# A change to a kernel

A Trainium2 kernel in Tile. Each change is traced through the code before it is run; then its result is given, and at the end why.

## The inputs

From the reference program:

~~~python
D_MODEL = 2048
BATCH = 1
SEQ = 256
DEPTH = 1
HEAD_DIM = 128
N_MEM = 256
GRID_W = 64
DIL_PAIRS = ((128, 1), (512, 4), (2048, 16))
A_HEADS_PER_GROUP = 2
A_HEADS = A_HEADS_PER_GROUP * len(DIL_PAIRS)
A_BLOCK = 64
B_Q_HEADS = 6
B_KV_HEADS = 2
B_QBLOCK = 128
ROPE_THETA = 10000.0
C_HEADS = 4
N_BRANCH = 3
REL_BUCKETS = 32
REL_MAX_DIST = 1024
D_FF = -(-8 * D_MODEL // (3 * 256)) * 256
EPS = 1e-6
NEG = -1e30
A_W = A_HEADS * HEAD_DIM
A_OUT_W = A_HEADS_PER_GROUP * HEAD_DIM
B_QW = B_Q_HEADS * HEAD_DIM
B_KVW = B_KV_HEADS * HEAD_DIM
C_W = C_HEADS * HEAD_DIM
IN_SPLITS = (A_W, A_W, A_W, B_QW, B_KVW, B_KVW, C_W, N_BRANCH * D_MODEL)
IN_W = sum(IN_SPLITS)
kernel_name = "hybrid_gated_dilated_gqa_mem_encoder"
_drawn_inputs = setup_inputs
def setup_inputs(seed: int = 0) -> dict:
    key = jax.random.key(seed)
    ks = jax.random.split(key, 24)
    f32 = jnp.float32
    def w(k, shape, fan_in):
        return jax.random.normal(k, shape, f32) * (fan_in ** -0.5)
    def gain(k, shape):
        return 1.0 + 0.05 * jax.random.normal(k, shape, f32)
    Dp = DEPTH
    return {
        "x": jax.random.normal(ks[0], (BATCH, SEQ, D_MODEL), f32),
        "mem": jax.random.normal(ks[1], (BATCH, N_MEM, D_MODEL), f32),
        "rel_bias": 0.5 * jax.random.normal(ks[2], (REL_BUCKETS, A_HEADS), f32),
        "g_mix": gain(ks[3], (Dp, D_MODEL)),
        "w_in": w(ks[4], (Dp, D_MODEL, IN_W), D_MODEL),
        "g_qa": gain(ks[5], (Dp, HEAD_DIM)),
        "g_ka": gain(ks[6], (Dp, HEAD_DIM)),
        "g_qb": gain(ks[7], (Dp, HEAD_DIM)),
        "g_kb": gain(ks[8], (Dp, HEAD_DIM)),
        "g_mem": gain(ks[9], (Dp, D_MODEL)),
        "w_mem_kv": w(ks[10], (Dp, D_MODEL, 2 * C_W), D_MODEL),
        "g_qc": gain(ks[11], (Dp, HEAD_DIM)),
        "g_kc": gain(ks[12], (Dp, HEAD_DIM)),
        "w_br_a": w(ks[13], (Dp, A_OUT_W, D_MODEL), A_OUT_W),
        "w_br_b": w(ks[14], (Dp, B_QW, D_MODEL), B_QW),
        "w_br_c": w(ks[15], (Dp, C_W, D_MODEL), C_W),
        "w_o": w(ks[16], (Dp, D_MODEL, D_MODEL), D_MODEL),
        "g_ffn": gain(ks[17], (Dp, D_MODEL)),
        "w_ffn_in": w(ks[18], (Dp, D_MODEL, 2 * D_FF), D_MODEL),
        "w_ffn_out": w(ks[19], (Dp, D_FF, D_MODEL), D_FF),
    }
def setup_inputs(seed=0):
    import zlib
    import numpy as np
    out = dict(_drawn_inputs(seed))
    spreads = {}
    factors = {'g_mix': 6.194,
     'g_qa': 8.0,
     'g_ka': 8.0,
     'g_qb': 8.0,
     'g_kb': 8.0,
     'g_mem': 8.0,
     'g_qc': 8.0,
     'g_kc': 8.0,
     'g_ffn': 8.0}
    for name, (base, spread) in spreads.items():
        noise = np.random.default_rng([zlib.crc32(name.encode()), seed]).standard_normal(out[name].shape)
        drawn = base * np.exp(spread * noise) if base else spread * noise
        out[name] = __import__('jax').numpy.asarray(drawn.astype(out[name].dtype))
    for name, factor in factors.items():
        out[name] = (out[name] * factor).astype(out[name].dtype)
    return out
~~~

## The kernel

This version passes the check below.

~~~python
import math
from contextlib import ExitStack
import numpy as np
import concourse.bass as bass
import concourse.tile as tile
from concourse import mybir
from concourse.masks import make_identity
from concourse._compat import with_exitstack
F32 = mybir.dt.float32
F32R = mybir.dt.float32r
I32 = mybir.dt.int32
AF = mybir.ActivationFunctionType
ALU = mybir.AluOpType
AX = mybir.AxisListType
P = 128
S = 256
T = S // P
D = 2048
KT = D // P
HD = 128
DFF = 5632
NC = 512
KF = DFF // P
PK = 2
AHEAD = 4
HEAD_GAINS = ("qa", "ka", "qb", "kb", "qc", "kc")
HEAD_LAG, SM_LAG, EVAC_LAG, PV_LAG = 5, 6, 3, 2
EPS = 1e-6
SCALE = 1.0 / math.sqrt(HD)
NEG = -1e30
A_HEADS, B_HEADS, B_KV, C_HEADS = 6, 6, 2, 4
DILS = ((64, 1), (64, 4), (64, 16))
BUCKETS, MAX_DIST = 32, 1024
GRID_W, THETA = 64, 10000.0
RELS = 2 * S - 1
_OFF = {"qa": 0, "ka": 6, "va": 12, "qb": 18, "kb": 24, "vb": 26, "qc": 28}
SLOTS = [(s[:2], int(s[2])) for s in """
    qc0 qc1 qc2 qc3  kb0 qb0 qb1 qb2  kb1 qb3 qb4 vb0  qb5 vb1 va0 va2
    ka0 ka2 ka4 qa0  qa2 qa4 ka1 ka3  ka5 qa1 qa3 qa5  va4 va1 va3 va5""".split()]
MEM_SLOTS = [("kc", _i) for _i in range(4)] + [("vc", _i) for _i in range(4)]
STEPS_GATE = [
    ("l0 l1 X0 X1 r0 W0 r1 W1 d4 P0 P1 d5 Y0 Y1 Q0 Q1 Z0 Z1 d6", "H0 D4 H1 D5 D6 D7", "d7"),
    ("l0 l1 X0 . . X1 r0 W0 r1 W1 P0 P1 . Y0 Q0 Q1 Y1", "Z0 Z1 H0 D4 H1 D5 D6 D7", "d4 d5 d6 d7"),
    ("l0 l1 X0 X1 . r0 W0 r1 W1 P0 P1 . Y0 Y1 . Q0 Q1 .", "Z0 Z1 D4 H0 D5 H1 D6 D7", "d4 d5 d6 d7")]
STEPS_O = ("l0 X0 . r0 W0 . P0 Y0 . Q0 .", "Z0 D2 H0 D3 d2 D6 d3 D7 D4 D5", "d6 d7 d4 d5")
STEPS_O2 = ("l0 X0 . r0 W0 . P0 Y0 . Q0 .", "Z0 D2 H0 D3 d2 D4 D5 d3 D6 D7", "d4 d5 d6 d7")
STEPS_FFN0 = ("l0 l1 X0 X1 . r0 W0 . r1 W1 . P0 P1 . Y0 Q0 Q1 Y1", "Z0 Z1 D6 H0 D7 H1 D4 D5", "d6 d7 d4 d5")
STEPS_FFN = ("l0 l1 X0 X1 . r0 W0 r1 W1 P0 P1 . Y0 Y1 . Q0 Q1 .", "Z0 Z1 D4 H0 D5 H1 D6 D7", "d4 d5 d6 d7")
STEPS_LAST = ("l0 l1 X0 X1 . r0 W0 . r1 W1 . P0 P1 . Y0 Q0 Q1 Y1", "Z0 Z1 H0 H1 D4 D5", "d4 d5")
STEPS_LAST2 = ("l0 l1 X0 X1 . r0 W0 r1 W1 P0 P1 . Y0 Q0 Q1 Y1", "Z0 Z1 D4 H0 D5 H1 d4 d5", "")
class InOrder:
    class _Engine:
        def __init__(self, owner, engine):
            self.owner, self.engine = owner, engine
        def __getattr__(self, name):
            op = getattr(self.engine, name)
            def issue(*args, **kw):
                ins = op(*args, **kw)
                if self.owner.on:
                    self.owner.tc.keep_in_program_order(ins)
                return ins
            return issue
    def __init__(self, tc):
        self.tc, self.on, self.before = tc, False, {}
        for name in ("tensor", "sync"):
            setattr(self, name, self._Engine(self, getattr(tc.nc, name)))
        for name in ("vector", "scalar", "gpsimd"):
            setattr(self, name, getattr(tc.nc, name))
    def follow(self, ins):
        if self.on:
            last = self.before.get(ins.ins.engine)
            if last is not None:
                self.tc.add_manual_dep(ins.ins, last, mybir.DependencyInfo(mybir.DependencyClass.NoSync,
                                                                           mybir.DependencyReason.DATA),
                                       reason="follow")
            self.before[ins.ins.engine] = ins.ins.name
@with_exitstack
def encoder_block(ctx: ExitStack, tc: tile.TileContext, a: dict, out: bass.AP):
    nc = InOrder(tc)
    const = ctx.enter_context(tc.tile_pool(name="const", bufs=1))
    small = ctx.enter_context(tc.tile_pool(name="small", bufs=4))
    wp = ctx.enter_context(tc.tile_pool(name="wp", bufs=4))
    rp = ctx.enter_context(tc.tile_pool(name="rp", bufs=6, side="right"))
    big = ctx.enter_context(tc.tile_pool(name="big", bufs=11, side="right"))
    mid = ctx.enter_context(tc.tile_pool(name="mid", bufs=5, side="right"))
    dram = ctx.enter_context(tc.tile_pool(name="dram", bufs=1, space=bass.MemoryType.DRAM))
    heads = ExitStack()
    early = heads.enter_context(tc.tile_pool(name="early", bufs=1))
    small.tile([P, 16], F32, name="fill", bufs=1)
    psum = ctx.enter_context(tc.tile_pool(name="psum", bufs=4, space=bass.MemoryType.PSUM))
    def s8(shape, name, dt=F32R, pool=None):
        return (pool or big).tile(shape, dt, name=name, tag="s8")
    def s4(shape, name, dt=F32):
        return mid.tile(shape, dt, name=name, tag="s4")
    def bank(name, tag="at"):
        return psum.tile([P, NC], F32, name=name, tag=tag, bufs=2 if tag in ("c1", "tp") else 4)
    def split(hi, lo, src, scale=None):
        if scale is None:
            nc.scalar.activation(hi, src, AF.Copy)
            nc.vector.tensor_sub(lo, src, hi.bitcast(F32))
        else:
            nc.scalar.activation(hi, src, AF.Copy, scale=scale)
            nc.vector.scalar_tensor_tensor(lo, src, scale, hi.bitcast(F32), op0=ALU.mult, op1=ALU.subtract)
    def rsqrt(v, shape):
        y = small.tile(shape, F32, name="rs_y")
        h = small.tile(shape, I32, name="rs_h")
        nc.follow(nc.vector.tensor_scalar(h, v.bitcast(I32), 1, None, op0=ALU.logical_shift_right))
        nc.follow(nc.vector.tensor_scalar(y.bitcast(I32), h, -1.0, float(0x5F3759DF), op0=ALU.mult, op1=ALU.add))
        for _ in range(3):
            t = small.tile(shape, F32, name="rs_t")
            y2 = small.tile(shape, F32, name="rs_y")
            nc.follow(nc.vector.scalar_tensor_tensor(t, y, -0.5, y, op0=ALU.mult, op1=ALU.mult))
            nc.follow(nc.vector.tensor_mul(t, t, v))
            nc.follow(nc.vector.scalar_tensor_tensor(y2, t, 1.5, y, op0=ALU.add, op1=ALU.mult))
            y = y2
        return y
    def row_scale(ss, r):
        v = small.tile([P, T], F32, name="rs_v")
        nc.follow(nc.vector.tensor_scalar(v, ss, 1.0 / D, EPS, op0=ALU.mult, op1=ALU.add))
        y = rsqrt(v, [P, T])
        nc.follow(nc.vector.tensor_copy(r[:, 0], y))
        nc.follow(nc.vector.tensor_mul(r[:, 1], y, y))
    side, now = [], [0]
    def advance(job):
        try:
            lag = next(job[1])
            job[0] = now[0] + (lag or 1)
            return lag is not None
        except StopIteration:
            side.remove(job)
            return True
    def start(steps):
        job = [0, steps]
        side.append(job)
        advance(job)
    def tick():
        now[0] += 1
        for job in list(side):
            if job[0] <= now[0] and advance(job):
                break
    def urgent(steps):
        while True:
            with tc.high_priority():
                try:
                    lag = next(steps)
                except StopIteration:
                    return
            yield lag
    def finish():
        while side:
            tick()
    spare = []
    free, place_of = [(rp, f"raw{i}") for i in range(7)], {}
    def release(raw):
        free.append(place_of.pop(id(raw))[1])
    def load(src, k0, nk, parts=1):
        place = free.pop(0)
        raw = place[0].tile([P, PK, NC], F32, name=place[1], bufs=1)
        place_of[id(raw)] = raw, place
        c = k0 % PK * NC
        for k in range(0, nk, nk // parts):
            n = nk // parts
            nc.sync.dma_start(out=raw[:, k:k + n].rearrange("p k n -> p (k n)"),
                              in_=src[k0 // PK][:, c + k * NC:c + (k + n) * NC])
        return raw
    made = [0]
    def product(src, lhs, nk, head=(), beside={}):
        made[0] += 1
        ps = [bank("mm", ("tp", "c1")[made[0] % 2]) for _ in range(T)]
        k0 = 0
        while k0 < nk:
            n = head[0] if head else min(PK, nk - k0)
            head = head[1:]
            if k0 in beside:
                start(beside[k0])
            lhs(k0)
            raw = load(src, k0, n)
            hi = wp.tile([P, PK, NC], F32R, name="whi", bufs=4)
            lo = wp.tile([P, PK, NC], F32R, name="wlo", bufs=4)
            split(hi[:, :n], lo[:, :n], raw[:, :n])
            release(raw)
            for i in range(n):
                k = k0 + i
                xh, xl = lhs(k)
                for t in range(T):
                    c = slice(t * P, (t + 1) * P)
                    nc.tensor.matmul(ps[t], lhsT=xh[:, c], rhs=hi[:, i], start=(k == 0), stop=False)
                    nc.tensor.matmul(ps[t], lhsT=xh[:, c], rhs=lo[:, i], start=False, stop=False)
                    nc.tensor.matmul(ps[t], lhsT=xl[:, c], rhs=hi[:, i], start=False, stop=(k == nk - 1))
                tick()
            k0 += n
        return ps
    def load_T(src, g, tag):
        tiles = [s8([P, 4, 2, S], tag) for _ in range(KT // 4)]
        raws, have = {}, set()
        def get(k, fetch=False):
            k0 = k // 2 * 2
            tl = tiles[k // 4]
            if k0 not in raws:
                raws[k0] = early.tile([P, 2, S], F32, name="rawT", bufs=4)
                nc.sync.dma_start(out=raws[k0], in_=src[k0 // 2].rearrange("p (k s) -> p k s", s=S))
            if not fetch and k0 not in have:
                have.add(k0)
                for i in range(k0, k0 + 2):
                    split(tl[:, i % 4, 0], tl[:, i % 4, 1], raws[k0][:, i - k0], g[:, i:i + 1])
            return tl[:, k % 4, 0], tl[:, k % 4, 1]
        get.tiles = tiles
        return get
    known = set()
    def row_sums(src, r, pace, name):
        ss = small.tile([P, T, 2], F32, name="rss", bufs=1)
        for t in range(T):
            for h in range(2):
                rows = s4([P, D // 2], "rows")
                nc.sync.dma_start(out=rows, in_=src[t * P:(t + 1) * P, h * (D // 2):(h + 1) * (D // 2)])
                yield pace
                nc.scalar.activation(rows, rows, AF.Square, accum_out=ss[:, t, h:h + 1])
        sr = small.tile([P, T], F32, name="ss", bufs=1)
        nc.vector.tensor_reduce(sr, ss, axis=AX.X, op=ALU.add)
        row_scale(sr, r)
        known.add(name)
    def transposed(src, dst, g=None, lag=1, also=None):
        full = None
        for h in range(2):
            if h:
                yield lag
            tp = bank("tp", "tp")
            for k in range(2):
                for t in range(T):
                    nc.tensor.transpose(tp[:, k * S + t * P:k * S + (t + 1) * P],
                                        src[t][:, (2 * h + k) * P:(2 * h + k + 1) * P], ident)
            if g is None:
                d = dst(2 * h, 2)
                split(d[0], d[1], tp.rearrange("p (k s) -> p k s", s=S))
            else:
                for k in range(2):
                    d = dst(2 * h + k, 1)
                    split(d[0], d[1], tp[:, k * S:(k + 1) * S], g(2 * h + k))
            if also is not None:
                if full is None:
                    full = s4([P, 2, 4, P], "ffull")
                to, of = full[:, :, 2 * h:2 * h + 2], tp.rearrange("p (k t s) -> p k t s", t=T, s=P)
                if g is None:
                    nc.scalar.activation(to, of, AF.Copy)
                else:
                    for k in range(2):
                        nc.scalar.activation(to[:, k], of[:, k], AF.Copy, scale=g(2 * h + k))
        if also is not None:
            token_sums(full, also)
    def token_sums(full, to):
        raw = s4([P, 2, 4, P], "fraw")
        nc.vector.tensor_sub(raw[:, :, :2], full[:, :, :2], full[:, :, 1::2])
        nc.vector.tensor_sub(raw[:, :, 2], raw[:, :, 1], full[:, :, 0])
        nc.vector.tensor_add(raw[:, :, 3], raw[:, :, 2], full[:, :, 2])
        split(to[:, :, 0], to[:, :, 1], raw)
    gT = const.tile([P, 3, KT], F32, name="gT")
    nc.scalar.dma_start(out=gT, in_=a["g_rows"])
    ident = const.tile([P, P], F32, name="ident")
    make_identity(tc.nc, ident)
    idle = bank("idle", "tp")
    for _ in range(11):
        nc.tensor.matmul(idle[:, :P], lhsT=ident, rhs=ident, start=True, stop=True)
    two = const.tile([P, 2], F32, name="two")
    nc.vector.memset(two[:, :1], 1.0)
    nc.scalar.activation(two[:, 1:], two[:, :1], AF.Copy)
    gh = early.tile([P, 6, HD], F32, name="gh")
    rope = early.tile([P, 2, T, HD // 2], F32, name="rope")
    turns = early.tile([P, 2, 2, T, HD], F32, name="turns")
    relb = const.tile([P, A_HEADS], F32, name="relb")
    def constants():
        v = a["g_heads"]
        nc.sync.dma_start(out=gh, in_=bass.AP(tensor=v.tensor, offset=v.offset, ap=[[0, P], [HD, 6], [1, HD]]))
        yield 1
        nc.sync.dma_start(out=rope, in_=a["rope"])
        nc.vector.memset(relb[:64], NEG)
        nc.sync.dma_start(out=relb[:BUCKETS], in_=a["rel_bias"])
        yield 4
        for i, name in enumerate(("qb", "kb")):
            g = gh[:, HEAD_GAINS.index(name)].rearrange("p (d c) -> p d c", c=2)
            for c in range(2):
                to = [turns[:, i, w].rearrange("p t (d c) -> p t d c", c=2)[:, :, :, c] for w in range(2)]
                of = [g[:, :, k].unsqueeze(1).broadcast_to([P, T, HD // 2]) for k in (c, 1 - c)]
                nc.vector.tensor_mul(to[0], rope[:, 0], of[0])
                nc.vector.scalar_tensor_tensor(to[1], rope[:, 1], 2.0 * c - 1.0, of[1], op0=ALU.mult, op1=ALU.mult)
    def hold(n, steps):
        yield n
        yield from steps
    def fetch(get, pace):
        for k in range(0, KT, 2):
            get(k)
            yield pace
    bias = []
    def biases():
        tiles = [s8([P, 3, T, S], f"bias{i}", F32) for i in range(2)]
        bias.extend(tiles)
        yield 4
        for g in range(3):
            oneh, ones = s4([P, NC], "oneh"), s4([P, NC], "ones", F32R)
            nc.sync.dma_start(out=oneh[:64], in_=a["onehot"][:, g])
            yield 3
            nc.scalar.activation(ones[:64], oneh[:64], AF.Copy)
            rep = small.tile([P, P], F32, name="rep", bufs=1)
            reps = small.tile([P, 2, P], F32R, name="reps", bufs=1)
            for i in range(2):
                nc.vector.tensor_copy(rep[:64, 64 * i:64 * i + 64],
                                      relb[:64, 2 * g + i:2 * g + i + 1].to_broadcast([64, 64]))
            ps = bank("bias_ps")
            split(reps[:64, 0], reps[:64, 1], rep[:64])
            for i in range(2):
                nc.tensor.matmul(ps, lhsT=reps[:64, i], rhs=ones[:64], start=(i == 0), stop=(i == 1))
            row = s4([P, RELS], "row")
            nc.scalar.activation(row, ps[:, :RELS], AF.Copy)
            flat = dram.tile([P, RELS], F32, name=f"flat{g}")
            nc.sync.dma_start(out=flat, in_=row)
            yield 2
            for i in range(2):
                for h in range(2):
                    nc.sync.dma_start(out=tiles[i][64 * h:64 * h + 64, g],
                                      in_=bass.AP(tensor=flat.tensor,
                                                  offset=flat.offset + 64 * i * RELS + S - 1 - P * (T - 1) - 64 * h,
                                                  ap=[[RELS - 1, 64], [P, T], [1, S]]))
            yield 1
    count, more = [0], []
    def halves(*srcs):
        count[0] += 1
        pool, n = (more[0], 1) if more and count[0] % 5 == 0 else (wp, 4)
        hi = pool.tile([P, PK, NC], F32R, name="whi", bufs=n)
        lo = pool.tile([P, PK, NC], F32R, name="wlo", bufs=n)
        n = 0
        for v in srcs:
            v = v.unsqueeze(1) if len(v.shape) == 2 else v
            o = slice(n, n + v.shape[1])
            nc.follow(nc.scalar.activation(hi[:, o], v, AF.Copy))
            due.append((lo[:, o], v, hi[:, o].bitcast(F32)))
            n += v.shape[1]
        return hi, lo
    due, last_kind = [], [""]
    def low(n):
        while len(due) > n:
            nc.follow(nc.vector.tensor_sub(*due.pop(0)))
    def pair(src, lhs, lists, done, doubles=(), forms=None, operand=None, fresh="", early=False):
        lists = [l.split() for l in lists]
        order = sum(lists, [])
        nd, wholes = len(doubles), {c: sum(o[0] == c for o in order) for c in "dD"}
        left = {"Y": 2 * nd + 2 * wholes["d"], "X": 6 * nd, "V": 2 * nd + 2 * wholes["d"],
                "W": 4 * nd + 2 * wholes["D"], "Q": 2 * wholes["D"]}
        if not early:
            left["X"] += left.pop("V")
        ends = "YV" if early else "YX", "WQ"
        stops = {"X": [left["X"] - n * nd for n in (2, 4, 6)], "W": [left["W"] - 2 * nd]}
        ps, raws, seen, ended = {}, {}, {}, set()
        tags = "at", "c1" if more else "tp"
        def new(b):
            ps[b] = bank("mm" + b, tags[b in "WQ"])
            return ps[b]
        def mul(b, st, hi, lo):
            first = b not in ps
            to = new(b) if first else ps[b]
            left[b] -= 1
            stop = left[b] == 0 or nd > 0 and left[b] in stops.get(b, ())
            for i, (x, w) in enumerate(((st[0], hi), (st[0], lo), (st[1], hi))):
                nc.tensor.matmul(to, lhsT=x, rhs=w, start=first and i == 0, stop=stop and i == 2,
                                 skip_group_check=nd > 0)
        def at(k, t):
            h, l = lhs(k)
            return h[:, t * P:(t + 1) * P], l[:, t * P:(t + 1) * P]
        def ending():
            for c, (a, b) in enumerate(ends):
                if left[a] == left[b] == 0 and c not in ended:
                    ended.add(c)
                    with tc.high_priority():
                        done(c, [ps[a], ps[b]])
        def whole(u, c):
            def ready():
                last_kind[0] = ""
                if operand and c == 0:
                    operand(2 * u, True)
                parts = 2 if operand and u + c == 0 else 1
                raw = load((src(u, c),), 0, PK, parts)
                if operand and c == 0:
                    operand(2 * u)
                elif operand and 2 * u + 2 < KT:
                    operand(2 * u + 2, True)
                hi, lo = halves(*(raw[:, k] for k in range(PK)) if parts == 2 else (raw,))
                release(raw)
                def products():
                    for t in range(T):
                        for k in range(2):
                            mul(ends[c][t], at(2 * u + k, t), hi[:, k], lo[:, k])
                    ending()
                return products
            return ready
        def begin(m):
            j = doubles[m][0]
            t1 = load((src(j, 1),), 0, PK)
            raws[m] = {"b11": load((src(j, 0),), 0, PK), "t": t1}
            nc.gpsimd.dma_start(out=t1.rearrange("p k n -> p (k n)"), in_=src(j, 0), accum_op=ALU.add)
        def begin2(m):
            j = doubles[m][1]
            raws[m].update({"b22": load((src(j, 1),), 0, PK), "b21": load((src(j, 0),), 0, PK)})
        def wake(b, hi):
            if b in fresh:
                nc.tensor.matmul(ps[b], lhsT=hi[:, 0, :P], rhs=hi[:, 0], start=True, stop=True)
        def phase_end(kind, hi):
            seen[kind] = seen.get(kind, 0) + 1
            if seen[kind] < nd:
                return
            with tc.high_priority():
                if early and kind == "Q":
                    u = s4([P, NC], "u")
                    nc.follow(nc.scalar.activation(u, ps["X"], AF.Copy))
                    nc.follow(nc.vector.tensor_add(ps["V"], ps["V"], u))
                elif kind == "X":
                    new("Y")
                    wake("Y", hi)
                    nc.follow(nc.scalar.activation(ps["Y"], ps["X"], AF.Copy))
                elif kind == "W":
                    raws["m5"] = s4([P, NC], "m5")
                    nc.follow(nc.scalar.activation(raws["m5"], ps["W"], AF.Copy))
                elif kind == "P":
                    nc.follow(nc.vector.tensor_sub(ps["W"], raws["m5"], ps["X"]))
                if kind == "Q":
                    new("Q")
                    wake("Q", hi)
                    nc.follow(nc.vector.tensor_sub(ps["Q"], raws["m5"], ps["X"]))
        def seventh(kind, m):
            of = {"X": "b11", "W": "t", "Y": "b21", "P": "t", "Z": "b22", "Q": "b11", "H": "b21"}[kind]
            bk = {"P": "X", "Q": "X", "H": ends[0][1], "Z": "W"}.get(kind, kind)
            needs = {"Y": "X", "P": "X", "Z": "P", "Q": "P", "H": "Q"}
            def ready():
                r = raws[m]
                raw = r[of]
                if kind in "PQH" and last_kind[0] == {"P": "W", "Q": "X", "H": "Y"}[kind] + str(m):
                    low(0)
                last_kind[0] = kind + str(m)
                if kind == "P":
                    nc.follow(nc.vector.tensor_add(raw, raw, r["b22"]))
                elif kind == "Q":
                    nc.follow(nc.vector.tensor_sub(raw, r["t"], raw))
                elif kind == "H":
                    nc.follow(nc.vector.tensor_add(raw, r["t"], raw))
                hi, lo = halves(raw)
                for n in {"Q": ["b11"], "Z": ["b22"], "H": ["t", "b21"]}.get(kind, ()):
                    release(r.pop(n))
                def products():
                    assert kind not in needs or seen.get(needs[kind], 0) == nd, (kind, seen)
                    assert kind != "Z" or seen["W"] == nd
                    for i in range(2):
                        j, jj = (2 * v + i for v in doubles[m])
                        st = {"X": lambda: at(j, 0), "Y": lambda: at(jj, 0), "H": lambda: at(jj, 1),
                              "W": lambda: forms(m, i, 0), "P": lambda: forms(m, i, 1),
                              "Z": lambda: forms(m, i, 2), "Q": lambda: forms(m, i, 3)}[kind]()
                        mul(bk, st, hi[:, i], lo[:, i])
                    phase_end(kind, hi)
                    ending()
                return products
            return ready
        def step(o):
            if o == ".":
                return None
            kind, n = o[0], int(o[1:])
            if kind in "dD":
                return whole(n, "dD".index(kind))
            if kind in "lr":
                return lambda: (begin if kind == "l" else begin2)(n)
            return seventh(kind, n)
        return [[step(o) for o in l] for l in lists]
    def run(pairs, ahead):
        nc.on = True
        def steps():
            tail = []
            for front, back, end in pairs:
                for s in front:
                    if s is not None:
                        yield s
                    elif tail:
                        yield tail.pop(0)
                yield from tail
                yield from back
                tail = end
            yield from tail
        waiting = []
        for ready in steps():
            products = ready()
            if products is None:
                continue
            low(1)
            waiting.append(products)
            if len(waiting) > ahead:
                waiting.pop(0)()
                tick()
        low(0)
        for products in waiting:
            products()
            tick()
        nc.on = False
    whole_k = lambda n: ("", " ".join(d + str(u) for u in range(n) for d in "dD"), "")
    block_pair = lambda w, n: lambda u, c: w[n + c][u]
    headT, V = {}, {}
    s2 = heads.enter_context(tc.tile_pool(name="s2", bufs=16))
    def take_slots(ps, slots, r, name="x"):
        n = sum(s[0][0] != "v" for s in slots)
        if n:
            y = s4([P, T, 4, HD], "y")
            sq = s4([P, T, 4, HD], "sq")
            ss = small.tile([P, T, 4], F32, name="hss")
            with tc.high_priority():
                for t in range(T):
                    src = ps[t][:, :n * HD].rearrange("p (n d) -> p n d", d=HD)
                    nc.scalar.activation(sq[:, t, :n], src, AF.Square)
                    nc.scalar.activation(y[:, t, :n], src, AF.Copy)
                nc.vector.tensor_reduce(ss[:, :, :n], sq[:, :, :n], axis=AX.X, op=ALU.add)
        if name not in known:
            yield EVAC_LAG
        while name not in known:
            yield None
        with tc.high_priority():
            for i in range(n, len(slots)):
                v = s2.tile([P, 2, T, HD], F32R, name="V", tag="s2")
                V[slots[i]] = v
                for t in range(T):
                    split(v[:, 0, t], v[:, 1, t], ps[t][:, i * HD:(i + 1) * HD], r[:, 0, t:t + 1])
        if n:
            yield EVAC_LAG
            v = small.tile([P, T, 4], F32, name="hv")
            f = small.tile([P, T, 4], F32, name="hf")
            each = lambda w: r[:, w].unsqueeze(2).broadcast_to([P, T, n])
            nc.vector.tensor_mul(ss[:, :, :n], ss[:, :, :n], each(1))
            nc.vector.tensor_scalar(v[:, :, :n], ss[:, :, :n], 1.0 / HD, EPS, op0=ALU.mult, op1=ALU.add)
            nc.vector.tensor_mul(f[:, :, :n], rsqrt(v[:, :, :n], [P, T, n]), each(0))
            yield EVAC_LAG
            for t in range(T):
                for j in range(n):
                    nc.scalar.activation(y[:, t, j], y[:, t, j], AF.Copy, scale=f[:, t, j:j + 1])
            turned = slots[0][0][1] == "b"
            rot = s4([P, T, 4, HD], "rot") if turned else None
            j = 0
            while j < n:
                m = 1
                while j + m < n and slots[j + m][0] == slots[j][0]:
                    m += 1
                if turned:
                    tab = turns[:, ("qb", "kb").index(slots[j][0])]
                    for t in range(T):
                        cs, sn = (tab[:, w, t].unsqueeze(1).broadcast_to([P, m, HD]) for w in range(2))
                        yt, other = y[:, t, j:j + m], sq[:, t, j:j + m]
                        nc.vector.tensor_mul(rot[:, t, j:j + m], yt, cs)
                        pairs = lambda v: v.rearrange("p n (d c) -> p n d c", c=2)
                        for c in range(2):
                            nc.vector.tensor_mul(pairs(other)[:, :, :, c], pairs(yt)[:, :, :, 1 - c],
                                                 pairs(sn)[:, :, :, c])
                        nc.vector.tensor_add(rot[:, t, j:j + m], rot[:, t, j:j + m], other)
                else:
                    g = gh[:, HEAD_GAINS.index(slots[j][0])]
                    nc.gpsimd.tensor_mul(y[:, :, j:j + m], y[:, :, j:j + m],
                                         g.unsqueeze(1).unsqueeze(1).broadcast_to([P, T, m, HD]))
                j += m
            y = rot if turned else y
        if n:
            yield HEAD_LAG
            for j in range(n):
                tp = bank("hT")
                for t in range(T):
                    nc.tensor.transpose(tp[:, t * P:(t + 1) * P], y[:, t, j], ident)
                hT = s2.tile([P, 2, S], F32R, name="headT", tag="s2")
                with tc.high_priority():
                    split(hT[:, 0], hT[:, 1], tp[:, :S])
                headT[slots[j]] = hT
                if j % 2 and j < n - 1:
                    yield 1
        yield 2
        run_jobs()
    def attend(qs, ks, vs, bias, kt):
        g = len(qs)
        pr = s8([P, T, 3, S], "pr", F32)
        mx = small.tile([P, T], F32, name="mx")
        row = [T - 1 - t if bias is not None else t for t in range(T)]
        for i in range(g):
            sc = bank("sc")
            q, k = headT[qs[i]], headT[ks[i]]
            for t in range(T):
                c = slice(t * P, (t + 1) * P)
                o = sc[:, row[t] * S:(row[t] + 1) * S]
                nc.tensor.matmul(o, lhsT=q[:, 0, c], rhs=k[:, 0], start=True, stop=False)
                nc.tensor.matmul(o, lhsT=q[:, 0, c], rhs=k[:, 1], start=False, stop=False)
                nc.tensor.matmul(o, lhsT=q[:, 1, c], rhs=k[:, 0], start=False, stop=True)
            scv = sc.rearrange("p (t s) -> p t s", s=S)
            if bias is not None:
                nc.vector.scalar_tensor_tensor(pr[:, :, i, :], scv, SCALE, bias[:, i], op0=ALU.mult, op1=ALU.add)
                yield 1
        srcs, scale = (scv, SCALE) if bias is None else (pr.rearrange("p t g s -> p t (g s)"), 1.0)
        nc.vector.tensor_reduce(mx, srcs, axis=AX.X, op=ALU.max)
        nm = small.tile([P, T], F32, name="nm")
        nc.vector.tensor_scalar(nm, mx, -scale, None, op0=ALU.mult)
        den = small.tile([P, T], F32, name="den")
        dst = pr[:, :, :g, :].rearrange("p t g s -> p t (g s)")
        for t in range(T):
            nc.scalar.activation(dst[:, t], srcs[:, t], AF.Exp, bias=nm[:, t:t + 1], scale=scale,
                                 accum_out=den[:, t:t + 1])
        inv = small.tile([P, T], F32, name="inv")
        nc.vector.reciprocal(inv, den)
        for t in range(T):
            nc.vector.tensor_scalar(dst[:, t], dst[:, t], inv[:, t:t + 1], None, op0=ALU.mult)
        yield SM_LAG
        while not all(v in V for v in vs):
            yield None
        pTs = []
        def turn(i):
            tp = bank("pT")
            for k in range(T):
                for t in range(T):
                    nc.tensor.transpose(tp[:, k * S + t * P:k * S + (t + 1) * P],
                                        pr[:, row[t], i, k * P:(k + 1) * P], ident)
            pT = s4([P, 2, T, S], "pT", F32R)
            with tc.high_priority():
                split(pT[:, 0], pT[:, 1], tp.rearrange("p (k s) -> p k s", s=S))
            pTs.append(pT)
        turn(0)
        ops = bank("o")
        for i in range(g):
            yield PV_LAG
            if i + 1 < g:
                turn(i + 1)
            v, pT = V[vs[i]], pTs[i]
            for k in range(T):
                nc.tensor.matmul(ops[:, :S], lhsT=v[:, 0, k], rhs=pT[:, 0, k], start=(i + k == 0), stop=False)
                nc.tensor.matmul(ops[:, :S], lhsT=v[:, 0, k], rhs=pT[:, 1, k], start=False, stop=False)
                nc.tensor.matmul(ops[:, :S], lhsT=v[:, 1, k], rhs=pT[:, 0, k], start=False,
                                 stop=(i == g - 1 and k == T - 1))
        o = oT[kt // 4]
        split(o[:, kt % 4, 0], o[:, kt % 4, 1], ops[:, :S])
    jobs = [([("qc", h)], [("kc", h)], [("vc", h)], 2 + h) for h in range(C_HEADS)]
    jobs += [([("qb", h)], [("kb", h // 3)], [("vb", h // 3)], 6 + h) for h in range(B_HEADS)]
    jobs += [(*[[(n, i + 2 * g) for g in range(3)] for n in ("qa", "ka", "va")], i) for i in range(2)]
    def run_jobs():
        while jobs and all(s in headT for s in jobs[0][0] + jobs[0][1]):
            q, k, v, kt = jobs.pop(0)
            start(attend(q, k, v, bias[kt] if kt < 2 else None, kt))
    scales = const.tile([P, 3, 2, T], F32, name="scales")
    r_m, r_x, r_f = (scales[:, i] for i in range(3))
    memT = load_T(a["memT"], gT[:, 1], "memT")
    xT = load_T(a["xT"], gT[:, 0], "xT")
    def beginning():
        start(hold(6, row_sums(a["mem"], r_m, 3, "mem")))
        start(hold(10, constants()))
        start(hold(5, fetch(xT, 2)))
        yield pair(block_pair(a["w_mem"], 0), memT, whole_k(KT // 2),
                   lambda c, r: start(take_slots(r, MEM_SLOTS[4 * c:4 * c + 4], r_m, "mem")), operand=memT)
    run(beginning(), 3)
    oT = [s8([P, 4, 2, S], f"oT{i}") for i in range(3)]
    ol = lambda k: (oT[k // 4][:, k % 4, 0], oT[k // 4][:, k % 4, 1])
    for c in range(8):
        sums = {} if c else {0: row_sums(a["x"], r_x, 4, "x")}
        start(take_slots(product(a["w_qkv"][c], xT, KT, beside=sums), SLOTS[4 * c:4 * c + 4], r_x))
        if c == 0:
            start(biases())
    mg = [s8([P, D], f"mg{t}", F32) for t in range(T)]
    form_room = lambda n: [s8([P, 2, 2, 4, P], "forms") for _ in range(n)]
    gforms = []
    def gate_forms():
        yield 4
        gforms.extend(form_room(2))
        for g in range(2):
            full = s4([P, 2, 4, P], "ffull")
            hi, lo = (xT.tiles[g][:, :, i].rearrange("p (h i) s -> p h i s", i=2).bitcast(F32) for i in range(2))
            nc.vector.tensor_add(full.rearrange("p i (h t) s -> p h i (t s)", t=T), hi, lo)
            yield 2
            token_sums(full, gforms[g])
            yield 4
    for j in range(2):
        if j:
            start(gate_forms())
        n0 = j * NC
        gp = product(a["w_gate"][j], xT, KT)
        sg = s4([P, T, NC], "sg")
        for t in range(T):
            nc.scalar.activation(sg[:, t], gp[t], AF.Sigmoid, scale=r_x[:, 0, t:t + 1])
        bp = product(a["w_br"][j][:1], ol, 2)
        for t in range(T):
            nc.vector.tensor_mul(mg[t][:, n0:n0 + NC], bp[t], sg[:, t])
    finish()
    heads.close()
    more.append(ctx.enter_context(tc.tile_pool(name="more", bufs=1)))
    spare.append(ctx.enter_context(tc.tile_pool(name="spare", bufs=1)))
    free.extend((spare[0], f"more{i}") for i in range(2))
    class Part:
        def __init__(self, tl):
            self.tl = tl
        def tile(self, *args, **kw):
            return self.tl
    tail = ctx.enter_context(tc.tile_pool(name="tail", bufs=4))
    both = s8([P, 2, PK, NC], "both", F32, tail)
    free.extend((Part(both[:, i]), f"both{i}") for i in range(2))
    home = lambda n: big if n == 3 else tail
    mT, x1T, x, room = {}, [], [], []
    ss1 = const.tile([P, T, 4], F32, name="ss1")
    by_room = lambda tiles: lambda m, i, f: (tiles()[m][:, i, 0, (f + 1) % 4], tiles()[m][:, i, 1, (f + 1) % 4])
    TWO = (0, 1), (2, 3)
    def merging():
        nth = 0
        for b, (g0, k0, k1) in enumerate(((0, 0, 2), (8, 2, 6), (4, 6, 12))):
            for j in (0, 2) if b else (2,):
                sg, br = {}, {}
                def gates(c, r, j=j, b=b, sg=sg, br=br):
                    sg[c] = s4([P, T, NC], "sg")
                    for t in range(T):
                        nc.scalar.activation(sg[c][:, t], r[t], AF.Sigmoid, scale=r_x[:, 0, t:t + 1])
                    if c in br:
                        merge(c, [br[c][:, t] for t in range(T)], j, b, sg)
                def branch(c, r, j=j, b=b, sg=sg, br=br):
                    if c in sg:
                        return merge(c, r, j, b, sg)
                    br[c] = s4([P, T, NC], "br")
                    for t in range(T):
                        nc.scalar.activation(br[c][:, t], r[t], AF.Copy)
                def merge(c, r, j, b, sg):
                    n0 = (j + c) * NC
                    for t in range(T):
                        nc.vector.tensor_mul(sg[c][:, t] if b else mg[t][:, n0:n0 + NC], r[t], sg[c][:, t])
                    def later():
                        yield 1
                        for t in range(T):
                            m = mg[t][:, n0:n0 + NC]
                            nc.vector.tensor_add(m, m, sg[c][:, t])
                        if b == 2:
                            to = mT[j + c] = s8([P, 2, 4, S], "mT", pool=home(j + c))
                            if j + c == 0:
                                room.extend(form_room(1))
                            yield 4
                            yield from transposed([mg[t][:, n0:n0 + NC] for t in range(T)],
                                                  lambda k, n: (to[:, 0, k:k + n], to[:, 1, k:k + n]),
                                                  lag=2, also=room[0] if j + c == 0 else None)
                    if b:
                        start(urgent(later()))
                front, back, end = pair(block_pair(a["w_gate"], g0 + j), xT, STEPS_GATE[min(nth, 2)], gates, TWO,
                                        by_room(lambda: gforms), early=nth == 0, fresh="Y" if nth < 2 else "")
                n = (k1 - k0) // 2
                of_br = pair(lambda u, c, j=j, k0=k0: a["w_br"][j + c][k0 // PK + u], lambda k, k0=k0: ol(k0 + k),
                             ("", " ".join(o + str(u) for o in ("dD" if nth else "Dd") for u in range(n)), ""), branch)[1]
                yield (front, back + of_br, end) if nth else (front, back, end + of_br)
                nth += 1
    x1l = lambda k: (x1T[k // 4][:, 0, k % 4], x1T[k // 4][:, 1, k % 4])
    def projecting():
        def rows():
            yield 16
            for t in range(T):
                x.append(s8([P, D], f"x{t}", F32))
                nc.sync.dma_start(out=x[t], in_=a["x"][t * P:(t + 1) * P, :])
                yield 1
        start(rows())
        mTl = lambda k: (mT[k // 4][:, 0, k % 4], mT[k // 4][:, 1, k % 4])
        ended = []
        for n in (0, 2):
            def add(c, r, n=n):
                xc = [x[t][:, (n + c) * NC:(n + c + 1) * NC] for t in range(T)]
                for t in range(T):
                    nc.vector.tensor_add(xc[t], r[t], xc[t])
                ended.append(n + c)
                last = len(ended) == 4
                def later():
                    yield 1
                    sq = s4([P, T, NC], "sq")
                    for t in range(T):
                        nc.scalar.activation(sq[:, t], xc[t], AF.Square, accum_out=ss1[:, t, n + c:n + c + 1])
                    if last:
                        nc.scalar.activation(two[:, 1:], two[:, :1], AF.Silu)
                        yield 1
                        ssr = small.tile([P, T], F32, name="ss", bufs=1)
                        nc.follow(nc.vector.tensor_reduce(ssr, ss1, axis=AX.X, op=ALU.add))
                        row_scale(ssr, r_f)
                    yield 2
                    if not x1T:
                        x1T.extend(s8([P, 2, 4, S], "x1T") for _ in range(4))
                        room.extend(form_room(3))
                    yield from transposed(xc, lambda k, m: (x1T[n + c][:, 0, k], x1T[n + c][:, 1, k]),
                                          lambda k: gT[:, 2, 4 * (n + c) + k:4 * (n + c) + k + 1], 2,
                                          also=room[2 + n + c] if n == 0 else None)
                start(urgent(later()))
            yield pair(block_pair(a["w_o"], n), mTl, STEPS_O2 if n else STEPS_O, add, TWO[:1], by_room(lambda: room))
    def store(t, o):
        nc.sync.dma_start(out=out[t * P:(t + 1) * P, o], in_=x[t][:, o])
        yield 1
    def feeding():
        for c0, c1 in ((0, 4), (4, 8), (8, KF // 4)):
            hT = {}
            last = c1 == KF // 4
            hTl = lambda k, hT=hT: (hT[k // 4][:, 0, k % 4], hT[k // 4][:, 1, k % 4])
            for n in range(c0, c1):
                av = []
                def hidden(c, v, av=av, n=n - c0, hT=hT):
                    if c == 1:
                        av.append(s4([P, T, NC], "av"))
                        for t in range(T):
                            nc.scalar.activation(av[0][:, t], v[t], AF.Silu, scale=r_f[:, 0, t:t + 1])
                        return
                    for t in range(T):
                        nc.vector.tensor_mul(av[0][:, t], av[0][:, t], v[t])
                    def later():
                        tl = hT[n] = s8([P, 2, 4, S], "hT", pool=home(n))
                        yield 3
                        yield from transposed([av[0][:, t] for t in range(T)],
                                              lambda k, m: (tl[:, 0, k:k + m], tl[:, 1, k:k + m]), lag=2,
                                              also=room[n] if n < 2 else None)
                    start(urgent(later()))
                yield pair(lambda u, c, n=n: a["w_ffn"][n][2 * u + 1 - c], x1l, STEPS_FFN if n else STEPS_FFN0, hidden,
                           TWO, by_room(lambda: room[2:]))
            pairs = (STEPS_LAST, STEPS_LAST2) if last else (STEPS_FFN, STEPS_FFN)
            for n in (0, 2):
                def output(c, r, n=n, last=last):
                    final = last and n == 2 and c == 0
                    w = NC // 2 if final else NC
                    for t in range(T):
                        for h in range(NC // w):
                            o = slice((n + c) * NC + h * w, (n + c) * NC + (h + 1) * w)
                            nc.vector.scalar_tensor_tensor(x[t][:, o], r[t][:, h * w:(h + 1) * w],
                                                           r_f[:, 0, t:t + 1], x[t][:, o],
                                                           op0=ALU.mult, op1=ALU.add)
                            if last:
                                start(hold(1 if n else 4, store(t, o)))
                yield pair(lambda u, c, n=n, c0=c0: a["w_ffn_out"][n + c][2 * c0 + u], hTl, pairs[n // 2], output,
                           TWO, by_room(lambda: room))
    def everything():
        for stage in (merging, projecting, feeding):
            yield from stage()
    run(everything(), 4)
    finish()
def _bucket(rel):
    nb = BUCKETS // 2
    n = abs(rel)
    me = nb // 2
    if n < me:
        b = n
    else:
        b = min(nb - 1, me + int(math.log(n / me) / math.log(MAX_DIST / me) * (nb - me)))
    return b + (nb if rel > 0 else 0)
def _onehot():
    m = np.zeros((64, 3, NC), np.float32)
    for g, (radius, dil) in enumerate(DILS):
        for i in range(RELS):
            rel = i - (S - 1)
            ok = rel % dil == 0 and abs(rel // dil) <= radius
            m[_bucket(rel) if ok else BUCKETS, g, i] = 1.0
    return m
def _rope():
    rows = S // GRID_W
    r = np.repeat(np.arange(rows), GRID_W).astype(np.float32)
    c = np.tile(np.arange(GRID_W), rows).astype(np.float32)
    nf = HD // 4
    inv = (np.float64(THETA) ** (-np.arange(nf, dtype=np.float32) / np.float32(nf)).astype(np.float64)).astype(np.float32)
    ang = np.concatenate([r[:, None] * inv, c[:, None] * inv], -1).astype(np.float64)
    t = np.stack([np.cos(ang), np.sin(ang)]).astype(np.float32)
    return t.reshape(2, T, P, HD // 2).transpose(2, 0, 1, 3)
def _blocks(w):
    k, n = w.shape
    return w.reshape(k // P // PK, PK, P, n // NC, NC).transpose(3, 0, 2, 1, 4).reshape(n // NC, -1, P, PK * NC)
def _pairs(v, w):
    return np.stack([v, w], 2).reshape(v.shape[0], -1, *v.shape[2:])
def _layout(i):
    w_in = i["w_in"][0]
    cols = np.concatenate([np.arange(P) + P * (_OFF[n] + j) for n, j in SLOTS])
    by_k = lambda v: v[0].reshape(KT, P).T
    toks = lambda v: v[0].T.reshape(KT // 2, 2, P, S).transpose(0, 2, 1, 3).reshape(KT // 2, P, 2 * S)
    f = i["w_ffn_in"][0]
    d = {
        "x": i["x"][0], "mem": i["mem"][0], "xT": toks(i["x"]), "memT": toks(i["mem"]),
        "g_rows": np.stack([by_k(i[n]) for n in ("g_mix", "g_mem", "g_ffn")], 1),
        "g_heads": np.concatenate([i["g_" + n] for n in HEAD_GAINS]),
        "rel_bias": i["rel_bias"],
        "w_qkv": _blocks(w_in[:, cols]), "w_gate": _blocks(w_in[:, 32 * P:]),
        "w_mem": _blocks(i["w_mem_kv"][0]),
        "w_br": _blocks(np.concatenate([i["w_br_a"][0], i["w_br_c"][0], i["w_br_b"][0]])),
        "w_o": _blocks(i["w_o"][0]),
        "w_ffn": _pairs(_blocks(f[:, :DFF]), _blocks(f[:, DFF:])),
        "w_ffn_out": _blocks(i["w_ffn_out"][0]),
        "onehot": _onehot(), "rope": _rope(),
    }
    return d
def kernel(**inputs):
    import concourse.bacc as _bacc
    from concourse.bass_utils import run_bass_kernel_spmd as _run
    inputs = {n: np.asarray(v) for n, v in inputs.items()}
    nc = _bacc.Bacc("TRN2", target_bir_lowering=False, num_devices=1, dynamic_dma_scratch_size=4096)
    arrays, aps = {}, {}
    for name, v in _layout(inputs).items():
        v = np.ascontiguousarray(v)
        arrays[f"in_{name}"] = v
        aps[name] = nc.dram_tensor(f"in_{name}", v.shape, mybir.dt.from_np(v.dtype), kind="ExternalInput").ap()
    out = nc.dram_tensor("out_0", (S, D), F32, kind="ExternalOutput").ap()
    with tile.TileContext(nc, schedule_with_timeline_sim=True) as tc:
        encoder_block(tc, aps, out)
    r = _run(nc, [arrays], core_ids=[0])
    return r.results[0]["out_0"].reshape(1, S, D)
~~~

## The check

Each version is built for the chip and then run in the instruction-level simulator with its race detector on. The run must end, and the outputs must be finite and agree with the reference within bounds. A version can fail by a data race, a semaphore race, a deadlock, NaN or inf, wrong values, a read of memory that it has not written, or a refusal by the build. The simulator fills memory that was never written with NaN and refuses most reads of bytes that still belong to an earlier tile. Tile gives a tile its slot at its first write; tiles of one tag take their slots in the order in which the code first writes them, while other ready work may be reordered; a deadlock over slots is found when the kernel is built.

## Change 1, to the kernel above

~~~diff
--- before.py
+++ after.py
@@ -39,8 +39,8 @@
     ka0 ka2 ka4 qa0  qa2 qa4 ka1 ka3  ka5 qa1 qa3 qa5  va4 va1 va3 va5""".split()]
 MEM_SLOTS = [("kc", _i) for _i in range(4)] + [("vc", _i) for _i in range(4)]
 STEPS_GATE = [
-    ("l0 l1 X0 X1 r0 W0 r1 W1 d4 P0 P1 d5 Y0 Y1 Q0 Q1 Z0 Z1 d6", "H0 D4 H1 D5 D6 D7", "d7"),
-    ("l0 l1 X0 . . X1 r0 W0 r1 W1 P0 P1 . Y0 Q0 Q1 Y1", "Z0 Z1 H0 D4 H1 D5 D6 D7", "d4 d5 d6 d7"),
+    ("l0 l1 X0 X1 r0 W0 r1 W1 d4 P0 P1 d5 Y0 Y1 Q0 Q1 Z0 Z1 d6", "D4 H0 D5 H1 D6 D7", "d7"),
+    ("l0 l1 X0 . . X1 r0 W0 r1 W1 P0 P1 . Y0 Q0 Q1 Y1", "Z0 Z1 D4 H0 D5 H1 D6 D7", "d4 d5 d6 d7"),
     ("l0 l1 X0 X1 . r0 W0 r1 W1 P0 P1 . Y0 Y1 . Q0 Q1 .", "Z0 Z1 D4 H0 D5 H1 D6 D7", "d4 d5 d6 d7")]
 STEPS_O = ("l0 X0 . r0 W0 . P0 Y0 . Q0 .", "Z0 D2 H0 D3 d2 D6 d3 D7 D4 D5", "d6 d7 d4 d5")
 STEPS_O2 = ("l0 X0 . r0 W0 . P0 Y0 . Q0 .", "Z0 D2 H0 D3 d2 D4 D5 d3 D6 D7", "d4 d5 d6 d7")
@@ -101,25 +101,33 @@
         else:
             nc.scalar.activation(hi, src, AF.Copy, scale=scale)
             nc.vector.scalar_tensor_tensor(lo, src, scale, hi.bitcast(F32), op0=ALU.mult, op1=ALU.subtract)
-    def rsqrt(v, shape):
+    def root_of(v, shape, to):
         y = small.tile(shape, F32, name="rs_y")
         h = small.tile(shape, I32, name="rs_h")
         nc.follow(nc.vector.tensor_scalar(h, v.bitcast(I32), 1, None, op0=ALU.logical_shift_right))
         nc.follow(nc.vector.tensor_scalar(y.bitcast(I32), h, -1.0, float(0x5F3759DF), op0=ALU.mult, op1=ALU.add))
         for _ in range(3):
+            yield 1
             t = small.tile(shape, F32, name="rs_t")
             y2 = small.tile(shape, F32, name="rs_y")
             nc.follow(nc.vector.scalar_tensor_tensor(t, y, -0.5, y, op0=ALU.mult, op1=ALU.mult))
             nc.follow(nc.vector.tensor_mul(t, t, v))
+            yield 1
             nc.follow(nc.vector.scalar_tensor_tensor(y2, t, 1.5, y, op0=ALU.add, op1=ALU.mult))
             y = y2
-        return y
+        to.append(y)
+    def rsqrt(v, shape):
+        y = []
+        for _ in root_of(v, shape, y):
+            pass
+        return y[0]
     def row_scale(ss, r):
         v = small.tile([P, T], F32, name="rs_v")
         nc.follow(nc.vector.tensor_scalar(v, ss, 1.0 / D, EPS, op0=ALU.mult, op1=ALU.add))
-        y = rsqrt(v, [P, T])
-        nc.follow(nc.vector.tensor_copy(r[:, 0], y))
-        nc.follow(nc.vector.tensor_mul(r[:, 1], y, y))
+        y = []
+        yield from root_of(v, [P, T], y)
+        nc.follow(nc.vector.tensor_copy(r[:, 0], y[0]))
+        nc.follow(nc.vector.tensor_mul(r[:, 1], y[0], y[0]))
     side, now = [], [0]
     def advance(job):
         try:
@@ -217,7 +225,8 @@
                 nc.scalar.activation(rows, rows, AF.Square, accum_out=ss[:, t, h:h + 1])
         sr = small.tile([P, T], F32, name="ss", bufs=1)
         nc.vector.tensor_reduce(sr, ss, axis=AX.X, op=ALU.add)
-        row_scale(sr, r)
+        for _ in row_scale(sr, r):
+            pass
         known.add(name)
     def transposed(src, dst, g=None, lag=1, also=None):
         full = None
@@ -750,6 +759,11 @@
         start(rows())
         mTl = lambda k: (mT[k // 4][:, 0, k % 4], mT[k // 4][:, 1, k % 4])
         ended = []
+        def root():
+            yield 6
+            ssr = small.tile([P, T], F32, name="ss", bufs=1)
+            nc.follow(nc.vector.tensor_reduce(ssr, ss1, axis=AX.X, op=ALU.add))
+            yield from row_scale(ssr, r_f)
         for n in (0, 2):
             def add(c, r, n=n):
                 xc = [x[t][:, (n + c) * NC:(n + c + 1) * NC] for t in range(T)]
@@ -764,10 +778,7 @@
                         nc.scalar.activation(sq[:, t], xc[t], AF.Square, accum_out=ss1[:, t, n + c:n + c + 1])
                     if last:
                         nc.scalar.activation(two[:, 1:], two[:, :1], AF.Silu)
-                        yield 1
-                        ssr = small.tile([P, T], F32, name="ss", bufs=1)
-                        nc.follow(nc.vector.tensor_reduce(ssr, ss1, axis=AX.X, op=ALU.add))
-                        row_scale(ssr, r_f)
+                        start(urgent(root()))
                     yield 2
                     if not x1T:
                         x1T.extend(s8([P, 2, 4, S], "x1T") for _ in range(4))
~~~

### Trace

1. The diff, hunk by hunk.
 - `STEPS_GATE[0]` and `[1]`: in the back lists `H0 D4 H1 D5` becomes `D4 H0 D5 H1`. This touches raw places, `whi`/`wlo` slots and PSUM banks V/X, W and Q.
 - `rsqrt` becomes the generator `root_of`, with two `yield 1` per Newton trip. A draining `rsqrt` wraps it. Tags: `rs_y`, `rs_h`, `rs_t`.
 - `row_scale` becomes a generator that writes `r[:, 0]` and `r[:, 1]` at its end.
 - `row_sums` drains `row_scale` with a `for`.
 - `projecting` gains `root()`: `yield 6`, the reduce of `ss1`, then `row_scale(ssr, r_f)`.
 - `later()` in `add` starts `urgent(root())` in place of `yield 1`, the reduce and `row_scale`.

2. Gate order, banks. Can D4 run before H0? For nth = 0 `early` is true, so `ends` is ("YV", "WQ") and H goes to `ends[0][1]`, which is V. D4 goes to W and Q. W exists since W0. Q is made by `new("Q")` at the end of phase Q, and Z0 and Z1 come after that. H asserts only `seen["Q"] == nd`, still true after D4. For nth = 1 H goes to X, and D4 again touches only W and Q. The product counts in `left` depend on how many steps there are, not on their order, so `stop` and `ending()` still fall on the last product of each bank. The banks close.

3. Gate order, raw places. By now `free` has 7 + 2 + 2 = 11 places. After l0, l1, r0 and r1, eight are held. Q releases `b11` twice and Z releases `b22` twice, which leaves `t` and `b21` twice, four in all. D4 takes one more and releases it within its own `ready`. Five of 11 are in use, so `free.pop(0)` does not run dry. H0 then adds in place, `tensor_add(raw, r["t"], raw)`. The last earlier reader of that `b21` as input is the low half of Y0, long flushed by `low(1)`. Nothing is wrong here.

4. Drained callers. `row_sums` runs `for _ in row_scale(sr, r): pass` before `known.add(name)`, so r_m and r_x are written in the same place in the code as before. `rsqrt` returns `y[0]` from `to.append(y)`, the last `y2`. `take_slots` gets the same value. `rs_y` takes four tiles per call with `bufs=4`, and each trip needs only the previous one. These callers are unchanged.

5. Now the undrained caller. Is `r_f` written, in code order, before its first reader? The reader is in `hidden`, for c == 1: `nc.scalar.activation(av[0][:, t], v[t], AF.Silu, scale=r_f[:, 0, t:t + 1])`. It is called from `ending()` inside `products()`. The writer now sits in a side job, advanced only by `tick()`, which `run` calls after each `products`. So ticks must be counted.

6. Start of the count. The fourth `add` needs bank pair Y, X of the second `w_o` pair, which ends with d7, the last of the tail `d4 d5 d6 d7`. The next front, `STEPS_FFN0`, is `l0 l1 X0 X1 . r0 W0 . r1 W1 . P0 P1 . Y0 Q0 Q1 Y1`, with four dots. Each dot takes one tail step, so d7 follows P1. The l and r steps return None and cause no tick. The products from d7 on are:
 1 d7, 2 Y0, 3 Q0, 4 Q1, 5 Y1, 6 Z0, 7 Z1, 8 D6, 9 H0, 10 D7, 11 H1, 12 D4, 13 D5.
 Readies run four ahead, but products keep this order with one tick after each. Let now = N during d7; product i then runs at now = N + i - 1.

7. The jobs. In d7, `start(urgent(later()))` advances to `yield 1`, due N+1. Tick N+1 does the squares, the Silu on `two` and `start(urgent(root()))`, which stops at `yield 6`, due N+7. `later` yields 2, due N+3; `transposed` does its first half there and its second at N+5. So `x1T[2]` is traced after product 5, well before D4 at product 12, and that operand is in time. The earlier `later` jobs end within a few ticks of D7 of the `w_o` pair, before d7, so nothing competes with `root`.

8. `root` by hand:
 - N+7: reduce, `tensor_scalar`, the two seed ops, first yield.
 - N+8: `t` of trip 1. N+9: `y2` of trip 1.
 - N+10: `t` of trip 2. N+11: `y2` of trip 2.
 - N+12: `t` of trip 3, sixth yield.
 - N+13: last `y2`, then `tensor_copy(r[:, 0], y[0])` and `tensor_mul(r[:, 1], ...)`.
 So `r_f` is first written in the tick that follows product 13.

9. The read. When do W and Q of the first FFN pair reach zero? With nd = 2 and four D steps, `left["W"]` = 8 + 8 = 16 and `left["Q"]` = 8. W0 and W1 take 4 from W, Z0 and Z1 take 4 (`"Z": "W"`), and the four D steps take 8 from W and 8 from Q. The order is D6, D7, D4, D5, so both reach zero in D5, product 13. Its `ending()` calls `done(1, ...)`, hence `hidden(1, ...)`, at now = N+12. That is before tick N+13. Both Silu activations are therefore traced one tick ahead of the copy into `r_f`.

10. Could anything else have filled those bytes? `scales` is [P, 3, 2, T] and `r_f` is index 2. `row_sums` writes only indices 0 and 1. No memset touches `scales`, and `r_f` has no other writer. Could the dependency tracking repair the order? It works from the access history of instructions as they are traced, so a read traced first gets no edge from the later write; the write instead waits for the read. The high priority on `root` cannot move the copy ahead of that. In the old `later`, the whole of `row_scale` ran at N+2, which was in time.

11. Consequence. The ScalarE activation takes a [128,1] pointer scale and computes func(scale * in + bias), as the Trainium skill's ScalarE page states. No wait cycle arises, since the later write waits only on a read that can finish. No race arises either: the pair is ordered, but the wrong way round.

12. Weighing. The gate reorder, the drained callers and the `x1T` timing hold. The one fault is certain on every schedule, because it is fixed in the code order: `r_f` is read by the c == 1 Silu at product 13 and written only in the tick after it. The forecast is a read of memory never written. The same fault could instead be reported as NaN, which is the nearest alternative.

Verdict before the run: it reads memory that it has not written, or goes out of bounds (chance of passing: 5 in 100).

### Result

The version read memory that it had not written, or went out of bounds.

~~~text
RuntimeError: Attempt to read data for sbuf tensor scales_111 (id: 13) accessed memory that's uninitialized
~~~

## Trying a fix

Steps 8 to 10 of the trace already found this fault. The tensor `scales_111` (id: 13) in the message is `scales`, whose index 2 is `r_f`: the Silu read of product 13 is traced at N+12, the first write at tick N+13. The `yield 6` in `root` must shrink.

~~~diff
--- before.py
+++ after.py
@@ -761,5 +761,5 @@
         ended = []
         def root():
-            yield 6
+            yield 1
             ssr = small.tile([P, T], F32, name="ss", bufs=1)
             nc.follow(nc.vector.tensor_reduce(ssr, ss1, axis=AX.X, op=ALU.add))
~~~

`root` falls due at N+2 and reduces `ss1` there. `tick` advances one job at a time and `later` stands first, so `root` loses N+3 and N+5; its six further stages run at N+4, N+6, N+7, N+8, N+9 and N+10. `r_f` is thus written before product 13, with two ticks spare. No tile is added. A slot wait or race in the new gate order, hidden so far, remains a small risk. Chance of passing: 91 in 100.

The patched version passed the check.

The pass confirms that `r_f` is now written before the first Silu reads it; the patched version was not run on a chip. The fault is cured and all six yields of `root_of` stay, but the long start delay goes, so the reduce again precedes the transposes of the fourth `later`. "must shrink" is false: by count, three fewer yields in `root_of` with `yield 6` kept would also do (not run).

## Why change 1 failed

The rule comes from the code and from Tile's tracing: Tile orders accesses as they are traced, so a write traced after a read can only wait for that read and cannot supply it. A chip would be harmed too (not run): the Silu would scale by leftover bytes. Before the change, `row_scale` ran whole at N+2, which protected the read.

The trace in hindsight. Steps 6, 8 and 9 decided it, and their counts hold: thirteen products from d7, six yields, `left["W"]` 16, `left["Q"]` 8. Step 12 left open whether the fault would show as an unwritten read or as NaN; the message settles it as the read. The patched version keeps the gate order, the drained callers and the `x1T` timing, and passes with them, which agrees with steps 2 to 4 and 7. No step named a second fault, and none showed.

To carry over. When straight-line work is turned into a generator advanced by ticks, count its yields plus its start delay against the number of products before the first reader is traced, including ticks taken by another due job. In Tile a read traced before its write gets no protection from that write.
